# A change to a kernel

A Trainium2 kernel in raw Bass. Each change is traced through the code before it is run; then its result is given, and at the end why.

## The inputs

From the reference program:

~~~python
D_MODEL = 1024
BATCH = 1
SEQ = 512
DEPTH = 2
DEC_BATCH = 1
DEC_SEQ = 256
PAST_LEN = 128
HEAD_DIM = 64
N_ATT_HEADS = 8
N_KV_HEADS = 2
ATT_WIDTH = N_ATT_HEADS * HEAD_DIM
KV_WIDTH = N_KV_HEADS * HEAD_DIM
WINDOW = 128
BLOCK = 128
ROT_DIM = HEAD_DIM // 4
ROPE_THETA = 500000.0
MLSTM_WIDTH = D_MODEL - ATT_WIDTH
N_MLSTM_HEADS = 4
MLSTM_HEAD_DIM = MLSTM_WIDTH // N_MLSTM_HEADS
CHUNK = 128
CONV_WIDTH = 3
MIX_WIDTH = ATT_WIDTH + MLSTM_WIDTH
OFF_AQ = 0
OFF_AK = OFF_AQ + ATT_WIDTH
OFF_AV = OFF_AK + KV_WIDTH
OFF_MQ = OFF_AV + KV_WIDTH
OFF_MK = OFF_MQ + MLSTM_WIDTH
OFF_MV = OFF_MK + MLSTM_WIDTH
OFF_MO = OFF_MV + MLSTM_WIDTH
OFF_G = OFF_MO + MLSTM_WIDTH
N_GATE_COLS = 4 * N_MLSTM_HEADS
IN_WIDTH = OFF_G + N_GATE_COLS
N_MEM = 256
N_X_HEADS = 4
X_HEAD_DIM = D_MODEL // N_X_HEADS
N_EXPERTS = 16
N_GROUPS = 4
EXPERTS_PER_GROUP = N_EXPERTS // N_GROUPS
TOP_K = 2
D_FF_EXPERT = 512
MOE_BLOCK = 128
ALPHA = (2.0 * DEPTH) ** 0.25
BETA = (8.0 * DEPTH) ** -0.25
~~~

The reference program's inputs, by name, type and shape:

~~~text
x_prompt: float32 [1, 512, 1024]
x_sample: float32 [1, 256, 1024]
mem_prompt: float32 [1, 256, 1024]
mem_sample: float32 [1, 256, 1024]
w_in: float32 [2, 1024, 2832]
gate_bias: float32 [2, 16]
conv_w: float32 [2, 3, 1024]
conv_b: float32 [2, 1024]
attn_sink: float32 [2, 8]
attn_norm_g: float32 [2, 512]
mlstm_norm_g: float32 [2, 512]
w_out: float32 [2, 1024, 1024]
ln1_g: float32 [2, 1024]
ln1_b: float32 [2, 1024]
wq_mem: float32 [2, 1024, 1024]
wkv_mem: float32 [2, 1024, 2048]
wo_mem: float32 [2, 1024, 1024]
ln2_g: float32 [2, 1024]
ln2_b: float32 [2, 1024]
router_w: float32 [1024, 16]
router_bias: float32 [16]
w_gate: float32 [2, 16, 1024, 512]
w_up: float32 [2, 16, 1024, 512]
w_down: float32 [2, 16, 512, 1024]
ln3_g: float32 [2, 1024]
ln3_b: float32 [2, 1024]
~~~

## The kernel

This version passes the check below. Parts that the changes do not touch are left out, as marked.

~~~python
from contextlib import ExitStack
import numpy as np
import concourse.bass as bass
from concourse import mybir
F32 = mybir.dt.float32
F32R = mybir.dt.float32r
I32 = mybir.dt.int32
U32 = mybir.dt.uint32
ALU = mybir.AluOpType
ACT = mybir.ActivationFunctionType
AX = mybir.AxisListType
P = 128
DEPTH = 2
D = 1024
KD = D // P
SEQS = (512, 256)
T = sum(SEQS)
NC = T // P
# ... lines 19 to 25 left out
ATT = NH * HD
# ... lines 27 to 30 left out
HALF = ROT // 2
# ... lines 32 to 37 left out
XD = D // XH
NE = 16
GROUPS = 4
# ... lines 41 to 47 stand in the diff
FAR = 1.0e6
C_ID, C_STRICT, C_ONES, C_MASK = 0, 128, 256, 384
# ... lines 50 to 53 left out
C_FWD = C_SIN + NC * HALF
# ... lines 55 to 61 stand in the diff
SW_DIR = 1280
# ... lines 63 to 66 left out
Z_S, Z_PT = 0, GRP * 384
# ... lines 68 to 74 stand in the diff
    c[:, C_ONES:C_ONES + P] = 1.0
    c[:, C_MASK:C_MASK + P] = np.where(p[None, :] >= p[:, None], 0.0, NEG)
    c[:, C_MASK + 2 * P:C_MASK + 3 * P] = np.where(p[None, :] <= p[:, None], 0.0, NEG)
# ... lines 78 to 87 left out
    c[4:8, C_BWD] = 1.0
# ... lines 89 to 94 stand in the diff
          + [("v", c) for c in range(NC)] + [("o", c) for c in range(NC)])
# ... lines 96 to 99 left out
OUT_ORDER = ([("yt", c, 1) for c in range(4)] + [("wo", 0, 0), ("wo", 0, 1)] + [("yt", c, 1) for c in (4, 5)]
             + [("wo", c, h) for c in (1, 2) for h in range(2)] + [("mt", k) for k in range(KD)]
# ... lines 102 to 110 stand in the diff
    s = SEQ_OF[c]
    lo, hi = max(c - 1, BASE[s]), min(c + 1, BASE[s] + CHUNKS[s] - 1)
    return lo, hi - lo + 1, (lo - c + 1) * P
def tile_plan():
    place, used, turn = {}, [0] * 8, {}
    def add(key, banks):
        b = banks[turn.get(banks, 0) % len(banks)]
        turn[banks] = turn.get(banks, 0) + 1
        place[key] = (b, used[b])
        used[b] += 1
# ... lines 121 to 158 left out
    for key in OUT_ORDER:
        add(key, every)
    for keys in QUARTERS:
        for key in keys:
# ... lines 163 to 171 left out
    for i in range(12):
# ... lines 173 to 175 left out
        if i % 4 == 3:
            for m in range(4):
                add(("ox", i // 4, m), (3, 4))
            if i // 4:
                for c in (2 * (i // 4) - 2, 2 * (i // 4) - 1):
# ... lines 181 to 188 stand in the diff
            add(("xn", c, h), every)
    return place, before_experts
# ... lines 191 to 198 left out
UNIT = {name: n for n, (name, _) in enumerate(UNITS)}
AHEAD = SLOTS
assert DEPTH == 2 and [name for name, _ in UNITS[:AHEAD]] == ["kvg", "q", "mk"]
def build_program(nc, x_prompt, x_sample, mem_prompt, mem_sample, w_in, gate_bias, conv_w, conv_b, attn_sink,
# ... lines 203 to 210 stand in the diff
        def sem(name):
            s = ctx.enter_context(nc.semaphore(name))
            return s
        layer_sems = []
        def lsem(name):
            s = sem(name)
            layer_sems.append(s)
            return s
# ... lines 219 to 226 left out
        xT = xt_t[:, :].rearrange("p (k t) -> p k t", k=KD)
# ... lines 228 to 233 left out
        rrow = sb("running_max_rows", T)
        cst = sb("constants", C_ALL)
# ... lines 236 to 241 left out
        rbias = sb("router_bias_rows", NE)
        zn = sb("z_by_token", NC * 8)
# ... lines 244 to 249 stand in the diff
        one = cst[:, C_ONE:C_ONE + 1]
        def unit_view(name, cols, k=KD):
            s = UNIT[name] % SLOTS
            return ring[:, s * 4096:s * 4096 + k * cols].rearrange("p (k n) -> p k n", k=k)
# ... lines 254 to 284 left out
        xb = xt_t[:, 0:1024]
# ... lines 286 to 289 left out
        yb = xt_t[:, 3584:4608]
        zero_rows = y[:, NC - 1, ATT:D]
        r_at = [0]
        def rt(n, dt=F32):
            a = y_t[:, r_at[0]:r_at[0] + n]
# ... lines 295 to 310 stand in the diff
        router_loaded = sem("router_loaded")
        ahead = [sem(f"unit_loaded_ahead{n}") for n in range(AHEAD)]
        start_turned = sem("x_turned")
        start_left = sem("x_left_taken")
        start_right = sem("x_right_taken")
        zeros_made = sem("zeros_made")
        zeros_stored = sem("zeros_stored")
# ... lines 318 to 347 left out
        x_ready = lsem("x_ready")
# ... lines 349 to 357 stand in the diff
        d_loaded = lsem("down_weights_loaded")
        xT_filled = lsem("block_xT_filled")
# ... lines 360 to 373 left out
        y_stored = lsem("block_y_stored")
# ... lines 375 to 381 left out
        def tile_filled(eng, key):
            b, use = TILES[key]
            eng.wait_ge(filled[b], use + 1)
        def tile_drained(eng, key):
            b, use = TILES[key]
            eng.wait_ge(drained[b], use + 1)
        def bank_of(key):
            return banks[TILES[key][0]]
        def drain_sem(key):
            return drained[TILES[key][0]]
# ... lines 392 to 409 left out
        X_PARTS = ((0, 2), (2, 2), (4, 2))
# ... lines 411 to 417 stand in the diff
                load_ahead(sp, 0)
                sp.dma_start(rw_t[:, :].rearrange("p (k e) -> p k e", k=KD),
                             router_w.rearrange("(k p) e -> p k e", p=P)).then_inc(router_loaded, 16)
                sp.dma_start(rbias[:, :], router_bias.partition_broadcast(P)).then_inc(router_loaded, 16)
# ... lines 422 to 449 left out
        with nc.Fori(0, DEPTH) as l:
            with nc.Block() as block:
                @block.sync
                def _(sp):
# ... lines 454 to 469 left out
                    for n, (name, last) in enumerate(UNITS[AHEAD:], AHEAD):
                        load_unit(name, last, n)
# ... lines 472 to 497 stand in the diff
                    with sp.If(l < DEPTH - 1):
                        sp.wait_ge(ln_gained, 2)
                        sp.wait_ge(g_filled, n_blocks + 1)
                        sp.wait_ge(u_filled, n_blocks + 1)
                        sp.wait_ge(y_filled, 2 * n_blocks + 1)
# ... lines 503 to 509 left out
                def _(pool):
                    nc.gpsimd.memset(va[:, :, :, MD:MD + 1], 1.0).then_inc(ones_made, 1)
                    m = 0
                    for g, (h, s) in enumerate(ML_GROUPS):
                        for sc in range(CHUNKS[s]):
                            for d in range(2):
                                pool.wait_ge(d_exp, m + 1)
                                diag = dec[:, m // 2 % 2, d, 0:P] if d == 0 else dec[:, m // 2 % 2, d, sc * P:(sc + 1) * P]
                                sign = 1 if d == 0 else -1
# ... lines 519 to 533 stand in the diff
                    for c in range(NC):
                        for a in range(2):
                            nc.gpsimd.indirect_dma_start(
                                gath[:, a, c, :], None, slots_y[:, :],
                                bass.IndirectOffsetOnAxis(ap=slot_ids[:, a * NC + c:a * NC + c + 1].bitcast(U32), axis=0)).then_inc(gathered[c], 16)
                    pool.wait_ge(ln_rows_loaded[2], 32)
                    for c in range(NC):
                        pool.wait_ge(ln_scaled, c + 1)
                        nc.gpsimd.tensor_tensor(x[:, c, :], x[:, c, :], lnb, ALU.add).then_inc(x_out, 1)
                @block.scalar
                def _(act):
                    steps = [0]
                    def step(ins):
                        steps[0] += 1
                        ins.then_inc(act_done, 1)
                        act.wait_ge(act_done, steps[0])
                    signals = {}
                    def own(sem_):
                        signals[sem_.name] = signals.get(sem_.name, 0) + 1
                        act.wait_ge(sem_, signals[sem_.name])
# ... lines 554 to 593 left out
                    def stream_tile(key):
# ... lines 595 to 603 left out
                        elif key[0] == "v":
                            tile_filled(act, key)
                            nc.scalar.activation(va[:, key[1], :, 0:MD], bank_of(key)[:, :].rearrange("p (h d) -> p h d", h=MH),
                                                 ACT.Copy).then_inc(drain_sem(key), 1)
                            tile_drained(act, key)
# ... lines 609 to 615 stand in the diff
# ... lines 616 to 657 left out
                            tile_drained(act, ("rb", g, 0))
                            tile_drained(act, ("rb", g, 1))
# ... lines 660 to 781 left out
                    nc.scalar.activation(xpt[:, 2 * hp:2 * hp + 2, :, P:2 * P],
                                         bank_of(key)[:, :].rearrange("p (h m t) -> p h m t", h=2, m=MC),
                                         ACT.Copy).then_inc(drain_sem(key), 1)
# ... lines 785 to 798 stand in the diff
                    load_ln(2, ln3_g, ln3_b)
                    act.wait_ge(ids_ready, 1)
                    n_blocks = act.value_load(r_nbi[0:1, 0:1], min_val=1, max_val=BLOCKS)
                    act.sem_inc(g_ready, 1)
                    act.sem_inc(yl_ready, 1)
# ... lines 804 to 812 left out
                    with act.Fori(0, n_blocks) as b:
# ... lines 814 to 822 left out
                        act.wait_ge(y_stored, 16 * b + 16)
                        act.wait_ge(y_filled, 2 * b + 2)
# ... lines 825 to 831 stand in the diff
# ... lines 832 to 843 left out
                def _(dve):
                    steps = [0]
                    def step(ins):
                        steps[0] += 1
                        ins.then_inc(dve_done, 1)
                        dve.wait_ge(dve_done, steps[0])
                    signals = {}
                    def own(sem_):
                        signals[sem_.name] = signals.get(sem_.name, 0) + 1
                        dve.wait_ge(sem_, signals[sem_.name])
# ... lines 854 to 1009 left out
                    for g in range(10):
                        if g < 8:
                            h, s = ML_GROUPS[g]
                            n = CHUNKS[s]
                            for sc in range(n):
                                key = ("st", g, sc)
                                tile_filled(dve, key)
                                for d in range(2):
                                    dve.wait_ge(d_masked, m + 1)
                                    lo, hi = (sc, n) if d == 0 else (0, sc + 1)
                                    ins = v.tensor_tensor(sw_at(g, d, n, sc, lo, hi), bank_of(key)[:, lo * P:hi * P],
# ... lines 1021 to 1046 left out
                        if g >= 2:
# ... lines 1048 to 1051 left out
                            for t in range(CHUNKS[s]):
                                o_ = y[:, BASE[s] + t, ATT + h * MD:ATT + (h + 1) * MD]
                                ins = v.scalar_tensor_tensor(out=o_, in0=hsc[:, gg % 2, t, :], scalar=st[:, b + t:b + t + 1],
# ... lines 1055 to 1057 left out
                    def ln_stats(i, c):
                        o = 40 + 2 * (i % 2)
                        b = st[:, 70:82]
                        v.bn_stats(b[:, 0:6], x[:, c, 0:512])
                        step(v.bn_stats(b[:, 6:12], x[:, c, 512:D]))
                        v.bn_aggr(st[:, o:o + 2], b).then_inc(ln_var, 1)
                        own(ln_var)
                    def ln_apply(i, c):
                        o = 40 + 2 * (i % 2)
                        dve.wait_ge(ln_rows_loaded[i // NC], 32)
                        dve.wait_ge(ln_rstd, i + 1)
                        step(v.scalar_tensor_tensor(out=x[:, c, :], in0=x[:, c, :], scalar=st[:, o:o + 1], in1=lng,
                                                    op0=ALU.subtract, op1=ALU.mult))
# ... lines 1071 to 1084 stand in the diff
                        ln_apply(i, c)
                    def low_quarter(q):
                        dve.wait_ge(w_hi, q + 1)
                        hi, low = quarter_parts(q)
                        v.tensor_tensor(low, quarter_raw(q), hi.bitcast(F32), ALU.subtract).then_inc(w_lo, 1)
# ... lines 1090 to 1123 left out
                    for i in range(12):
# ... lines 1125 to 1127 left out
                        if i % 4 == 3:
                            cp = i // 4
                            for mm in (1, 3):
                                key = ("ox", cp, mm)
                                tile_filled(dve, key)
                                v.tensor_copy(xT[:, 2 * mm:2 * mm + 2, cp * 256:(cp + 1) * 256],
                                              bank_of(key)[:, :].rearrange("p (k t) -> p k t", k=2)).then_inc(drain_sem(key), 1)
                                tile_drained(dve, key)
# ... lines 1136 to 1152 stand in the diff
                        vi = val.rearrange("p (g i) -> p g i", i=4).unsqueeze(3).broadcast_to(four)
                        vj = val.rearrange("p (g j) -> p g j", j=4).unsqueeze(2).broadcast_to(four)
                        tri = cst[:, C_TRI:C_TRI + 16].rearrange("p (i j) -> p i j", i=4).unsqueeze(1).broadcast_to(four)
                        v.tensor_tensor(b1, vj, vi, ALU.is_gt)
                        step(v.tensor_tensor(b2, vj, vi, ALU.is_equal))
# ... lines 1158 to 1217 stand in the diff
                    n_blocks = dve.value_load(r_nbi[0:1, 0:1], min_val=1, max_val=BLOCKS)
                    dve.sem_inc(h_done, 1)
                    dve.sem_inc(yr_ready, 1)
# ... lines 1221 to 1243 left out
                def _(pe):
                    def take(key):
                        b, use = TILES[key]
                        if use:
                            pe.wait_ge(drained[b], use)
                        return banks[b]
                    def done(ins, key):
                        ins.then_inc(filled[TILES[key][0]], 1)
# ... lines 1252 to 1262 left out
                    def product(key, n, lhs, rhs, ks=KD):
                        ps = take(key)
                        for k in range(ks):
                            ins = pe.matmul(ps[:, 0:n], lhs(k), rhs(k), start=(k == 0), stop=(k == ks - 1))
                        done(ins, key)
# ... lines 1268 to 1460 left out
                    def cross_scores(i):
# ... lines 1462 to 1465 left out
                        for h in range(2):
                            for k in range(2):
                                j = 2 * (2 * hp + h) + k
# ... lines 1469 to 1481 stand in the diff
                        if i + 2 < 12:
# ... lines 1483 to 1485 left out
                        if i % 4 == 3:
# ... lines 1487 to 1499 left out
                            if cp:
# ... lines 1501 to 1503 left out
                                cross_out(2 * cp - 1)
                    for m in range(4):
# ... lines 1506 to 1540 stand in the diff
                    pe.sem_inc(u_filled, 1)
                    pe.sem_inc(y_filled, 1)
# ... lines 1543 to 1604 left out
def kernel(**inputs):
# ... lines 1606 to 1608 left out
    arrays, args = {}, []
    for name in _INS:
        a = np.ascontiguousarray(inputs[name])
# ... lines 1612 to 1618 stand in the diff
    return tuple(r.results[0][f"out_{i}"] for i in range(2))
~~~

## The check

Each version is built for the chip and then run in the instruction-level simulator with its race detector on. The run must end, and the outputs must be finite and agree with the reference within bounds. A version can fail by a data race, a semaphore race, a deadlock, NaN or inf, wrong values, a read of memory that it has not written, or a refusal by the build. The simulator fills memory that was never written with NaN and refuses most reads of bytes that still belong to an earlier tile.

## Change 1, to the kernel above

~~~diff
--- before.py
+++ after.py
@@ -41,7 +41,10 @@
 EPG = NE // GROUPS
 FF = 512
 BLOCKS = (2 * T - NE) // P + NE
-XBLOCKS = BLOCKS + 1
+XBLOCKS = BLOCKS + 2
+EXPERT_ROWS = T
+EXPERT_BLOCKS = EXPERT_ROWS // P
+ID_COLS = 16
 ALPHA = (2.0 * DEPTH) ** 0.25
 NEG = -1e30
 SLOTS = 3
@@ -55,7 +58,9 @@
 C_BWD, C_EPS_LN, C_EPS_RMS, C_ONE = C_FWD + 1, C_FWD + 2, C_FWD + 3, C_FWD + 4
 C_STEP = C_FWD + 5
 C_IOTA = C_STEP + NC
-C_ALL = C_IOTA + XBLOCKS
+C_BASE = C_IOTA + XBLOCKS
+C_ALL = C_BASE + NE
+C_ROWS = C_ALL + NC * ID_COLS
 M_QT, M_KT, M_KV, M_CONV = 0, 3072, 3840, 5376
 M_V = M_CONV + 8 * T
 M_ALL = M_V + NC * MH * (MD + 1)
@@ -68,7 +73,7 @@
 Z_R, Z_H = 0, 1024
 Z_ALL = 3080
 def constants():
-    c = np.zeros((P, C_ALL), np.float32)
+    c = np.zeros((P, C_ROWS), np.float32)
     p = np.arange(P)
     c[:, C_ID:C_ID + P] = np.eye(P)
     c[:, C_STRICT:C_STRICT + P] = p[:, None] < p[None, :]
@@ -89,6 +94,9 @@
     c[:, C_EPS_LN], c[:, C_EPS_RMS], c[:, C_ONE] = 1e-5, 1e-6, 1.0
     c[:, C_STEP:C_STEP + NC] = P * np.arange(NC)
     c[:, C_IOTA:C_IOTA + XBLOCKS] = np.arange(XBLOCKS)
+    c[:, C_BASE:C_BASE + NE] = EXPERT_ROWS * np.arange(NE)
+    tokens = (p[:, None] + P * np.arange(NC)[None, :]).astype(np.int32)
+    c[:, C_ALL:] = np.repeat(tokens, ID_COLS, axis=1).view(np.float32)
     return c
 GROUP_ORDER = [(c, n) for c in range(NC) for n in range(NKV)]
 STREAM = ([("cv", 4 + j, s) for j in range(4) for s in range(2)] + [("cv", j, s) for j in range(4) for s in range(2)]
@@ -102,9 +110,9 @@
              + [("wo", c, h) for c in range(3, NC) for h in range(2)])
 QUARTERS = [[("km", 2 * q), ("km", 2 * q + 1)] for q in range(4)] + [[("vm", q, 0), ("vm", q, 1)] for q in range(4)]
 ROUTER_PARTS = ((0, 4), (4, 1), (5, 1))
-ROUTER_ORDER = ([("wx", 4, 0), ("wx", 4, 1)] + [("x3", c, h) for c in (0, 1) for h in range(2)] + [("wx", 5, 0), ("wx", 5, 1)]
-                + [("x3", c, h) for c in (2, 3) for h in range(2)] + [("rl", 0)]
-                + [("x3", 4, 0), ("x3", 4, 1), ("rl", 1), ("x3", 5, 0), ("x3", 5, 1), ("rl", 2), ("rt",)])
+ROUTER_ORDER = ([("wx", 4, 0), ("wx", 4, 1)] + [("x3", c, h) for c in range(4) for h in range(2)] + [("rl", 0), ("wx", 5, 0),
+                ("x3", 4, 0), ("x3", 4, 1), ("rl", 1), ("rk", 0), ("wx", 5, 1), ("rk", 1), ("x3", 5, 0), ("x3", 5, 1),
+                ("rl", 2), ("rk", 2)])
 def slot_tiles(i):
     return STREAM[STARTS[i]:STARTS[i + 1]] if 0 <= i < 12 else []
 def keys_of(c):
@@ -181,8 +189,7 @@
                     for h in range(2):
                         add(("wx", c, h), (5, 6, 7))
     for key in ROUTER_ORDER:
-        add(key, {"wx": (5, 6, 7), "x3": (0, 1, 2, 3), "rl": (4, 5, 6), "rt": (7,)}[key[0]])
-    add(("rank",), (5,))
+        add(key, {"wx": (5, 6, 7), "x3": (0, 1, 2), "rl": (4,), "rk": (3,)}[key[0]])
     before_experts = list(used)
     for c in range(NC):
         for h in range(2):
@@ -203,8 +210,9 @@
                   attn_norm_g, mlstm_norm_g, w_out, ln1_g, ln1_b, wq_mem, wkv_mem, wo_mem, ln2_g, ln2_b,
                   router_w, router_bias, w_gate, w_up, w_down, ln3_g, ln3_b, consts, y_prompt, y_sample,
                   stop_after=None):
-    slots_x = nc.dram_tensor("slots_x", [XBLOCKS * P, D], F32).ap()
-    slots_y = nc.dram_tensor("slots_y", [XBLOCKS * P, D], F32).ap()
+    x_rows = nc.dram_tensor("x_rows", [T, D], F32).ap()
+    slot_tokens = nc.dram_tensor("slot_tokens", [NE * EXPERT_ROWS, ID_COLS], F32).ap()
+    slots_y = nc.dram_tensor("slots_y", [NE * EXPERT_ROWS, D], F32).ap()
     with ExitStack() as ctx:
         def sb(name, cols, dt=F32):
             return ctx.enter_context(nc.sbuf_tensor(name, [P, cols], dt))
@@ -244,6 +252,7 @@
         thr = sb("floor_by_token", NC * 8)
         cwb = sb("conv_taps", 32)
         st = sb("small", 120)
+        block_tokens = sb("block_tokens", ID_COLS)
         ident = cst[:, C_ID:C_ID + P]
         eps_ln = cst[:, C_EPS_LN:C_EPS_LN + 1]
         eps_rms = cst[:, C_EPS_RMS:C_EPS_RMS + 1]
@@ -295,16 +304,18 @@
             r_at[0] += n
             return a if dt == F32 else a.bitcast(dt)
         NS_ = NC * NE
-        r_s, r_sel, r_gs, r_m, r_w, r_t1, r_t2 = rt(NS_), rt(NS_), rt(24), rt(NS_), rt(NS_), rt(NS_), rt(NS_)
-        r_beat, r_beat2 = rt(384), rt(384)
+        r_s, r_sel, r_gs, r_m, r_w, r_t1 = rt(NS_), rt(NS_), rt(24), rt(NS_), rt(NS_), rt(NS_)
+        r_beat, r_beat2 = rt(256), rt(256)
         r_rank, r_gr, r_sum = rt(NS_), rt(24), rt(NC)
-        r_tot, r_cnt, r_nb, r_end, r_start, r_slot = rt(NS_), rt(NE), rt(NE), rt(NE), rt(NE), rt(NS_)
-        r_cmp, r_be, r_bei = rt(XBLOCKS * NE), rt(XBLOCKS), rt(XBLOCKS, I32)
+        r_before = rt(2 * NE)
+        r_nb, r_end, r_start, r_slot = rt(NE), rt(NE), rt(NE), rt(NS_)
+        r_cmp, r_cmp2 = rt(XBLOCKS * NE), rt(XBLOCKS * NE)
+        r_be, r_bei, r_first, r_row = rt(XBLOCKS), rt(XBLOCKS, I32), rt(XBLOCKS), rt(XBLOCKS, I32)
         r_nbi = rt(1, I32)
         r_slots, gw = rt(2 * NC), rt(2 * NC)
         slot_ids = rt(2 * NC, I32)
+        tokens = rrow[:, 0:NC * ID_COLS].rearrange("p (c n) -> p c n", c=NC)
         gath = mix[:, 0:2 * NC * D].rearrange("p (a c d) -> p a c d", a=2, c=NC)
-        scattered = sem("slots_scattered")
         gathered = [sem(f"outputs_gathered{c}") for c in range(NC)]
         consts_loaded = sem("constants_loaded")
         x_in = [sem(f"x_loaded{i}") for i in range(3)]
@@ -349,9 +360,16 @@
         xm_ready = lsem("cross_max_ready")
         xe_ready = lsem("cross_exp_ready")
         xp_ready = lsem("cross_probs_ready")
+        sig_ready = lsem("router_exp_ready")
         mask_ready = lsem("expert_mask_ready")
+        ids_loaded = lsem("block_tokens_loaded")
+        tokens_loaded = lsem("token_numbers_loaded")
         slots_ready = lsem("slots_ready")
         ids_ready = lsem("block_experts_ready")
+        scattered = lsem("slots_scattered")
+        x_saved = lsem("x_rows_saved")
+        gather_turn = lsem("block_gather_turn")
+        load_turn = lsem("block_tokens_turn")
         x_loaded = lsem("block_x_loaded")
         g_loaded = lsem("gate_weights_loaded")
         u_loaded = lsem("up_weights_loaded")
@@ -411,7 +429,7 @@
         with nc.Block() as start:
             @start.sync
             def _(sp):
-                sp.dma_start(cst[:, :], consts).then_inc(consts_loaded, 16)
+                sp.dma_start(cst[:, :], consts[:, 0:C_ALL]).then_inc(consts_loaded, 16)
                 xp_src = x_prompt[0].rearrange("(c p) d -> p c d", p=P)
                 for i, src in enumerate((xp_src[:, 0:2, :], xp_src[:, 2:4, :], x_sample[0].rearrange("(c p) d -> p c d", p=P))):
                     sp.dma_start(x[:, 2 * i:2 * i + 2, :], src).then_inc(x_in[i], 16)
@@ -472,26 +490,35 @@
                         if n == AHEAD + 1:
                             sp.wait_ge(zeros_made, 1)
                             with sp.If(l < 1):
-                                for slots in (slots_x, slots_y):
-                                    for h in range(2):
-                                        sp.dma_start(slots.rearrange("(b p) (h d) -> p b h d", p=P, h=2)[:, :, h, :],
-                                                     zero_rows.unsqueeze(1).broadcast_to([P, XBLOCKS, 512])).then_inc(zeros_stored, 16)
+                                each = NE * EXPERT_ROWS * ID_COLS // (P * 512)
+                                sp.dma_start(slot_tokens.rearrange("(p r) n -> p (r n)", p=P).rearrange("p (b n) -> p b n", b=each),
+                                             zero_rows.unsqueeze(1).broadcast_to([P, each, 512])).then_inc(zeros_stored, 16)
+                    tile_filled(sp, ("rb", 7, 1))
+                    sp.dma_start(rrow[:, 0:NC * ID_COLS], consts[:, C_ALL:C_ROWS]).then_inc(tokens_loaded, 16)
+                    for c in range(NC):
+                        sp.wait_ge(x_ready, NC + c + 1)
+                        sp.dma_start(x_rows[c * P:(c + 1) * P, :], x[:, c, :]).then_inc(x_saved, 16)
                     sp.wait_ge(ids_ready, 1)
                     n_blocks = sp.value_load(r_nbi[0:1, 0:1], min_val=1, max_val=BLOCKS)
                     tile_filled(sp, UNITS[-1][1])
-                    sp.wait_ge(scattered, l * (16 * 2 * NC) + 16 * 2 * NC)
-                    sp.dma_start(xb, slots_x[0:P, :]).then_inc(x_loaded, 16)
+                    sp.wait_ge(scattered, 16 * 2 * NC)
+                    by_block = slot_tokens.rearrange("(b p) n -> b p n", p=P)
+                    def load_tokens(at):
+                        row = sp.value_load(r_row[0:1, at], min_val=0, max_val=NE * EXPERT_BLOCKS - 1)
+                        sp.dma_start(block_tokens[:, :], by_block[row, :, :]).then_inc(ids_loaded, 16)
+                    load_tokens(slice(0, 1))
                     gs, us, ds = 2, 0, 1
                     with sp.Fori(0, n_blocks) as b:
                         e = sp.value_load(r_bei[0:1, bass.ds(b, 1)], min_val=0, max_val=NE - 1)
+                        sp.wait_ge(x_loaded, 16 * b + 16)
+                        sp.sem_inc(load_turn, 1)
+                        load_tokens(bass.ds(b + 1, 1))
                         wv = ring[:, gs * 4096:(gs + 1) * 4096].rearrange("p (k n) -> p k n", k=KD)
                         sp.wait_ge(g_filled, b + 1)
                         sp.dma_start(wv, w_gate[l, e].rearrange("(k p) n -> p k n", p=P)).then_inc(g_loaded, 16)
                         wv = ring[:, us * 4096:(us + 1) * 4096].rearrange("p (k n) -> p k n", k=KD)
                         sp.wait_ge(u_filled, b + 1)
                         sp.dma_start(wv, w_up[l, e].rearrange("(k p) n -> p k n", p=P)).then_inc(u_loaded, 16)
-                        sp.wait_ge(xT_filled, 2 * b + 2)
-                        sp.dma_start(xb, slots_x.rearrange("(b p) d -> b p d", p=P)[b + 1]).then_inc(x_loaded, 16)
                         wv = ring[:, ds * 4096:(ds + 1) * 4096].rearrange("p (k n) -> p k n", k=4)
                         sp.wait_ge(y_filled, 2 * b + 1)
                         sp.dma_start(wv, w_down[l, e].rearrange("(k p) n -> p k n", p=P)).then_inc(d_loaded, 16)
@@ -519,15 +546,29 @@
                                 nc.gpsimd.affine_select(out=diag, in_=diag, compare_op=ALU.is_ge, fill=0.0, base=0,
                                                         pattern=[[sign, P]], channel_multiplier=-sign).then_inc(d_masked, 1)
                                 m += 1
-                    pool.wait_ge(slots_ready, 1)
-                    pool.wait_ge(zeros_stored, 64)
-                    for a in range(2):
-                        for c in range(NC):
-                            nc.gpsimd.indirect_dma_start(
-                                slots_x[:, :], bass.IndirectOffsetOnAxis(ap=slot_ids[:, a * NC + c:a * NC + c + 1].bitcast(U32), axis=0),
-                                x[:, c, :], None).then_inc(scattered, 16)
+                    pool.wait_ge(zeros_stored, 16)
+                    pool.wait_ge(tokens_loaded, 16)
+                    for g, (c0, n) in enumerate(ROUTER_PARTS):
+                        pool.wait_ge(slots_ready, g + 1)
+                        for c in range(c0, c0 + n):
+                            for a in range(2):
+                                nc.gpsimd.indirect_dma_start(
+                                    slot_tokens[:, :], bass.IndirectOffsetOnAxis(ap=slot_ids[:, a * NC + c:a * NC + c + 1].bitcast(U32), axis=0),
+                                    tokens[:, c, :], None).then_inc(scattered, 16)
                     pool.wait_ge(ids_ready, 1)
                     n_blocks = pool.value_load(r_nbi[0:1, 0:1], min_val=1, max_val=BLOCKS)
+                    def gather_block():
+                        nc.gpsimd.indirect_dma_start(
+                            xb, None, x_rows[:, :],
+                            bass.IndirectOffsetOnAxis(ap=block_tokens[:, 0:1].bitcast(U32), axis=0)).then_inc(x_loaded, 16)
+                    pool.wait_ge(x_saved, 16 * NC)
+                    pool.wait_ge(ids_loaded, 16)
+                    gather_block()
+                    with pool.Fori(0, n_blocks) as b:
+                        pool.wait_ge(xT_filled, 2 * b + 2)
+                        pool.wait_ge(ids_loaded, 16 * b + 32)
+                        pool.sem_inc(gather_turn, 1)
+                        gather_block()
                     pool.wait_ge(y_stored, 16 * n_blocks + 16)
                     pool.sem_inc(all_stored, 1)
                     pool.wait_ge(all_stored, 1)
@@ -609,7 +650,7 @@
                         else:
                             tile_filled(act, key)
                             if key[1] == NC - 1:
-                                act.wait_ge(zeros_stored, 64)
+                                act.wait_ge(zeros_stored, 16)
                             nc.scalar.activation(y[:, key[1], ATT:D], bank_of(key)[:, :], ACT.Exp, scale=-1.0).then_inc(drain_sem(key), 1)
                             tile_drained(act, key)
                     def square_of(c):
@@ -785,14 +826,14 @@
                     tile_drained(act, key)
                     cross_tail(2)
                     for key in ROUTER_ORDER:
-                        if key[0] == "wx" and key[2] == 0:
+                        if key[0] == "wx" and key[2] == 1:
                             ln_scale(xl + key[1])
                         elif key[0] == "x3":
                             drain_turned(key, key[1], key[2])
                         elif key[0] == "rl":
                             c0, n = ROUTER_PARTS[key[1]]
                             tile_filled(act, key)
-                            nc.scalar.activation(rrow[0:NE, c0 * P:(c0 + n) * P], bank_of(key)[0:NE, 0:n * P], ACT.Exp,
+                            nc.scalar.activation(r_s[:, c0 * NE:(c0 + n) * NE], bank_of(key)[:, 0:n * NE], ACT.Exp,
                                                  scale=-1.0).then_inc(drain_sem(key), 1)
                             tile_drained(act, key)
                     act.wait_ge(x_ready, 2 * NC)
@@ -825,7 +866,8 @@
                         nc.scalar.activation(yb[:, 0:512], banks[5][:, :], ACT.Copy).then_inc(yl_ready, 1)
                         act.wait_ge(yl_ready, b + 2)
                         act.wait_ge(yr_ready, b + 2)
-                        act.dma_start(slots_y.rearrange("(b p) d -> b p d", p=P)[b], yb).then_inc(y_stored, 16)
+                        row = act.value_load(r_row[0:1, bass.ds(b, 1)], min_val=0, max_val=NE * EXPERT_BLOCKS - 1)
+                        act.dma_start(slots_y.rearrange("(b p) d -> b p d", p=P)[row], yb).then_inc(y_stored, 16)
                     act.preload_act_table_set("natural_log_exp_and_others")
                     for c in range(NC + 1):
                         if c < NC:
@@ -1071,14 +1113,16 @@
                         v.scalar_tensor_tensor(out=x[:, c, :], in0=x[:, c, :], scalar=st[:, o + 1:o + 2], in1=lnb,
                                                op0=ALU.mult, op1=ALU.add).then_inc(x_ready, 1)
                         own(x_ready)
+                    def residual_half(c, name, h):
+                        key = (name, c, h)
+                        tile_filled(dve, key)
+                        xh = x[:, c, 512 * h:512 * h + 512]
+                        v.scalar_tensor_tensor(out=xh, in0=xh, scalar=ALPHA, in1=bank_of(key)[:, :],
+                                               op0=ALU.mult, op1=ALU.add).then_inc(drain_sem(key), 1)
+                        tile_drained(dve, key)
                     def residual_ln(i, c, name):
                         for h in range(2):
-                            key = (name, c, h)
-                            tile_filled(dve, key)
-                            xh = x[:, c, 512 * h:512 * h + 512]
-                            v.scalar_tensor_tensor(out=xh, in0=xh, scalar=ALPHA, in1=bank_of(key)[:, :],
-                                                   op0=ALU.mult, op1=ALU.add).then_inc(drain_sem(key), 1)
-                            tile_drained(dve, key)
+                            residual_half(c, name, h)
                         tile_drained(dve, (name, c, 0))
                         tile_drained(dve, (name, c, 1))
                         ln_stats(i, c)
@@ -1136,17 +1180,12 @@
                             if cp:
                                 for c in (2 * cp - 2, 2 * cp - 1):
                                     residual_ln(NC + c, c, "wx")
-                    for c in (4, 5):
-                        residual_ln(NC + c, c, "wx")
-                    tile_filled(dve, ("rt",))
-                    v.tensor_scalar(r_s, bank_of(("rt",))[:, 0:NS_], 1.0, None, ALU.add).then_inc(drain_sem(("rt",)), 1)
-                    tile_drained(dve, ("rt",))
-                    step(v.reciprocal(r_s, r_s))
-                    def by_chunk(a):
-                        return a.rearrange("p (c e) -> p c e", c=NC)
-                    def to_chunks(a):
-                        return a.unsqueeze(1).broadcast_to([P, NC, NE])
-                    step(v.tensor_tensor(by_chunk(r_sel), by_chunk(r_s), to_chunks(rbias[:, :]), ALU.add))
+                    def part(a, c0, n, w=NE):
+                        return a[:, c0 * w:(c0 + n) * w]
+                    def by_chunk(a, n):
+                        return a.rearrange("p (c e) -> p c e", c=n)
+                    def to_chunks(a, n):
+                        return a.unsqueeze(1).broadcast_to([P, n, NE])
                     def ranks(val, n, out):
                         b1, b2 = (a[:, 0:n * 16].rearrange("p (g i j) -> p g i j", i=4, j=4) for a in (r_beat, r_beat2))
                         four = [P, n, 4, 4]
@@ -1158,60 +1197,94 @@
                         step(v.tensor_tensor(b2, b2, tri, ALU.mult))
                         step(v.tensor_tensor(b1, b1, b2, ALU.add))
                         step(v.tensor_reduce(out, b1, AX.X, ALU.add))
-                    ranks(r_sel, 24, r_rank)
-                    step(v.tensor_scalar(r_m, r_rank, 1.5, None, ALU.is_lt))
-                    step(v.tensor_tensor(r_t1, r_m, r_sel, ALU.mult))
-                    step(v.tensor_reduce(r_gs, r_t1.rearrange("p (g i) -> p g i", i=4), AX.X, ALU.add))
-                    ranks(r_gs, NC, r_gr)
-                    step(v.tensor_scalar(r_gr, r_gr, 0.5, None, ALU.is_lt))
-                    m_ = r_m.rearrange("p (g i) -> p g i", i=4)
-                    v.tensor_tensor(m_, m_, r_gr.unsqueeze(2).broadcast_to([P, 24, 4]), ALU.mult).then_inc(mask_ready, 1)
-                    own(mask_ready)
-                    dve.wait_ge(mask_ready, 1)
-                    key = ("rank",)
-                    tile_filled(dve, key)
-                    v.tensor_copy(r_slot, bank_of(key)[:, 0:NS_])
-                    v.tensor_copy(r_tot, bank_of(key)[:, NS_:2 * NS_]).then_inc(drain_sem(key), 1)
-                    tile_drained(dve, key)
-                    step(v.memset(r_cnt, 0.0))
-                    tile_drained(dve, key)
-                    for c in range(NC):
-                        sl = slice(c * NE, (c + 1) * NE)
-                        step(v.tensor_tensor(r_slot[:, sl], r_slot[:, sl], r_cnt, ALU.add))
-                        step(v.tensor_tensor(r_cnt, r_cnt, r_tot[:, sl], ALU.add))
+                    def choose(g):
+                        c0, n = ROUTER_PARTS[g]
+                        s_, sel, m_, rank = (part(a, c0, n) for a in (r_s, r_sel, r_m, r_rank))
+                        gs_, gr_ = part(r_gs, c0, n, GROUPS), part(r_gr, c0, n, GROUPS)
+                        t1 = r_t1[:, 0:n * NE]
+                        tile_drained(dve, ("rl", g))
+                        step(v.tensor_scalar(s_, s_, 1.0, None, ALU.add))
+                        step(v.reciprocal(s_, s_))
+                        step(v.tensor_tensor(by_chunk(sel, n), by_chunk(s_, n), to_chunks(rbias[:, :], n), ALU.add))
+                        ranks(sel, n * GROUPS, rank)
+                        step(v.scalar_tensor_tensor(out=t1, in0=rank, scalar=1.5, in1=sel, op0=ALU.is_lt, op1=ALU.mult))
+                        step(v.tensor_reduce(gs_, t1.rearrange("p (g i) -> p g i", i=4), AX.X, ALU.add))
+                        ranks(gs_, n, gr_)
+                        step(v.tensor_scalar(gr_, gr_, 0.5, None, ALU.is_lt))
+                        if g:
+                            before = r_before[:, 0:NE]
+                            if g == 1:
+                                v.tensor_reduce(before, part(r_m, 0, 4).rearrange("p (c e) -> p e c", c=4), AX.X, ALU.add)
+                            else:
+                                v.tensor_tensor(r_before[:, NE:2 * NE], before, part(r_m, 4, 1), ALU.add)
+                        v.scalar_tensor_tensor(out=m_.rearrange("p (g i) -> p g i", i=4), in0=rank.rearrange("p (g i) -> p g i", i=4),
+                                               scalar=1.5, in1=gr_.unsqueeze(2).broadcast_to([P, n * GROUPS, EPG]),
+                                               op0=ALU.is_lt, op1=ALU.mult).then_inc(mask_ready, 1)
+                        own(mask_ready)
+                    def place(g):
+                        c0, n = ROUTER_PARTS[g]
+                        key = ("rk", g)
+                        slot, m_, t1 = part(r_slot, c0, n), part(r_m, c0, n), r_t1[:, 0:n * NE]
+                        sa, sb_ = r_slots[:, c0:c0 + n], r_slots[:, NC + c0:NC + c0 + n]
+                        tile_filled(dve, key)
+                        if g == 2:
+                            v.tensor_copy(r_end, bank_of(key)[:, NE:2 * NE])
+                        v.tensor_tensor(by_chunk(slot, n), by_chunk(bank_of(key)[:, 0:n * NE], n),
+                                        to_chunks(cst[:, C_BASE:C_BASE + NE], n), ALU.add).then_inc(drain_sem(key), 1)
+                        tile_drained(dve, key)
+                        step(v.tensor_tensor(t1, slot, m_, ALU.mult))
+                        step(v.tensor_reduce(sb_, by_chunk(t1, n), AX.X, ALU.max))
+                        v.tensor_copy(slot_ids[:, NC + c0:NC + c0 + n], sb_)
+                        step(v.scalar_tensor_tensor(out=t1, in0=slot, scalar=FAR, in1=m_, op0=ALU.subtract, op1=ALU.mult))
+                        step(v.tensor_reduce(sa, by_chunk(t1, n), AX.X, ALU.min))
+                        step(v.tensor_scalar(sa, sa, FAR, None, ALU.add))
+                        v.tensor_copy(slot_ids[:, c0:c0 + n], sa).then_inc(slots_ready, 1)
+                        own(slots_ready)
+                    residual_ln(NC + 4, 4, "wx")
+                    choose(0)
+                    residual_half(5, "wx", 0)
+                    choose(1)
+                    place(0)
+                    residual_half(5, "wx", 1)
+                    tile_drained(dve, ("wx", 5, 0))
+                    tile_drained(dve, ("wx", 5, 1))
+                    ln_stats(NC + 5, 5)
+                    ln_apply(NC + 5, 5)
+                    place(1)
+                    choose(2)
+                    place(2)
                     cmp_ = r_cmp[:, 0:NE * NC].rearrange("p (e j) -> p e j", e=NE)
-                    step(v.tensor_tensor(cmp_, r_cnt.unsqueeze(2).broadcast_to([P, NE, NC]),
+                    step(v.tensor_tensor(cmp_, r_end.unsqueeze(2).broadcast_to([P, NE, NC]),
                                          cst[:, C_STEP:C_STEP + NC].unsqueeze(1).broadcast_to([P, NE, NC]), ALU.is_gt))
                     step(v.tensor_reduce(r_nb, cmp_, AX.X, ALU.add))
                     step(v.tensor_tensor_scan(r_end, cst[:, C_ONES:C_ONES + NE], r_nb, 0.0, ALU.mult, ALU.add))
                     step(v.tensor_tensor(r_start, r_end, r_nb, ALU.subtract))
-                    step(v.tensor_scalar(r_start, r_start, float(P), None, ALU.mult))
-                    step(v.tensor_tensor(by_chunk(r_slot), by_chunk(r_slot), to_chunks(r_start), ALU.add))
-                    sa, sb_ = r_slots[:, 0:NC], r_slots[:, NC:2 * NC]
-                    step(v.tensor_tensor(r_t1, r_slot, r_m, ALU.mult))
-                    step(v.tensor_reduce(sb_, by_chunk(r_t1), AX.X, ALU.max))
-                    step(v.tensor_scalar(r_t1, r_slot, FAR, None, ALU.subtract))
-                    step(v.tensor_tensor(r_t1, r_t1, r_m, ALU.mult))
-                    step(v.tensor_scalar(r_t1, r_t1, FAR, None, ALU.add))
-                    step(v.tensor_reduce(sa, by_chunk(r_t1), AX.X, ALU.min))
-                    v.tensor_copy(slot_ids, r_slots).then_inc(slots_ready, 1)
-                    cmp_ = r_cmp[:, :].rearrange("p (b e) -> p b e", e=NE)
+                    cmp_, cmp2 = (a[:, :].rearrange("p (b e) -> p b e", e=NE) for a in (r_cmp, r_cmp2))
                     shape = [P, XBLOCKS, NE]
-                    step(v.tensor_tensor(cmp_, cst[:, C_IOTA:C_IOTA + XBLOCKS].unsqueeze(2).broadcast_to(shape),
-                                         r_end.unsqueeze(1).broadcast_to(shape), ALU.is_ge))
-                    step(v.tensor_reduce(r_be, cmp_, AX.X, ALU.add))
-                    v.tensor_scalar(r_bei, r_be, float(NE - 1), None, ALU.min)
+                    block = cst[:, C_IOTA:C_IOTA + XBLOCKS]
+                    v.tensor_tensor(cmp_, block.unsqueeze(2).broadcast_to(shape), r_end.unsqueeze(1).broadcast_to(shape), ALU.is_ge)
+                    step(v.tensor_tensor(cmp2, block.unsqueeze(2).broadcast_to(shape),
+                                         r_start.unsqueeze(1).broadcast_to(shape), ALU.is_ge))
+                    v.tensor_reduce(r_be, cmp_, AX.X, ALU.add)
+                    step(v.tensor_tensor(cmp2, cmp2, r_start.unsqueeze(1).broadcast_to(shape), ALU.mult))
+                    v.tensor_scalar(r_be, r_be, float(NE - 1), None, ALU.min)
+                    step(v.tensor_reduce(r_first, cmp2, AX.X, ALU.max))
+                    step(v.tensor_tensor(r_first, block, r_first, ALU.subtract))
+                    step(v.tensor_scalar(r_first, r_first, float(EXPERT_BLOCKS - 1), None, ALU.min))
+                    v.tensor_copy(r_bei, r_be)
+                    v.scalar_tensor_tensor(out=r_row, in0=r_be, scalar=float(EXPERT_BLOCKS), in1=r_first, op0=ALU.mult, op1=ALU.add)
                     v.tensor_copy(r_nbi, r_end[:, NE - 1:NE]).then_inc(ids_ready, 1)
                     own(ids_ready)
+                    sa, sb_ = r_slots[:, 0:NC], r_slots[:, NC:2 * NC]
                     step(v.tensor_tensor(r_w, r_s, r_m, ALU.mult))
-                    step(v.tensor_reduce(r_sum, by_chunk(r_w), AX.X, ALU.add))
+                    step(v.tensor_reduce(r_sum, by_chunk(r_w, NC), AX.X, ALU.add))
                     step(v.reciprocal(r_sum, r_sum))
-                    step(v.tensor_tensor(by_chunk(r_w), by_chunk(r_w), r_sum.unsqueeze(2).broadcast_to([P, NC, NE]), ALU.mult))
+                    step(v.tensor_tensor(by_chunk(r_w, NC), by_chunk(r_w, NC), r_sum.unsqueeze(2).broadcast_to([P, NC, NE]), ALU.mult))
                     for a, s_ in ((0, sa), (1, sb_)):
-                        step(v.tensor_tensor(by_chunk(r_t1), by_chunk(r_slot), s_.unsqueeze(2).broadcast_to([P, NC, NE]), ALU.is_equal))
+                        step(v.tensor_tensor(by_chunk(r_t1, NC), by_chunk(r_slot, NC), s_.unsqueeze(2).broadcast_to([P, NC, NE]), ALU.is_equal))
                         step(v.tensor_tensor(r_t1, r_t1, r_w, ALU.mult))
-                        step(v.tensor_reduce(gw[:, a * NC:(a + 1) * NC], by_chunk(r_t1), AX.X, ALU.add))
-                    dve.wait_ge(scattered, l * (16 * 2 * NC) + 16 * 2 * NC)
+                        step(v.tensor_reduce(gw[:, a * NC:(a + 1) * NC], by_chunk(r_t1, NC), AX.X, ALU.add))
+                    dve.wait_ge(x_saved, 16 * NC)
                     for c in range(NC):
                         step(v.tensor_scalar(x[:, c, :], x[:, c, :], ALPHA, None, ALU.mult))
                     dve.wait_ge(ids_ready, 1)
@@ -1469,13 +1542,15 @@
                                 ins = pe.matmul(ps[:, h * NMEM:(h + 1) * NMEM], qx[:, j, c * P:(c + 1) * P],
                                                 km[:, j, mo:mo + NMEM], start=(k == 0), stop=(k == 1))
                         done(ins, key)
+                    w2 = [unit_view("wx0", 512), unit_view("wx1", 512)]
+                    def cross_half(c, h):
+                        product(("wx", c, h), 512, lambda k: xT[:, k, c * P:(c + 1) * P], lambda k: w2[h][:, k, :])
                     def cross_out(c):
                         if c == 0:
                             unit_ready("wx0")
                             unit_ready("wx1")
-                        w2 = [unit_view("wx0", 512), unit_view("wx1", 512)]
                         for h in range(2):
-                            product(("wx", c, h), 512, lambda k: xT[:, k, c * P:(c + 1) * P], lambda k: w2[h][:, k, :])
+                            cross_half(c, h)
                     cross_scores(0)
                     cross_scores(1)
                     for i in range(12):
@@ -1506,35 +1581,46 @@
                         tile_drained(pe, ("ox", 2, m))
                     pe.wait_ge(router_loaded, 32)
                     rw = rw_t[:, :].rearrange("p (k e) -> p k e", k=KD)
+                    strict, ones = cst[:, C_STRICT:C_STRICT + P], cst[:, C_ONES:C_ONES + P]
+                    def mask(c):
+                        return r_m[:, c * NE:(c + 1) * NE]
                     for key in ROUTER_ORDER:
                         if key[0] == "wx":
-                            if key[2] == 0:
-                                cross_out(key[1])
+                            cross_half(key[1], key[2])
                         elif key[0] == "x3":
                             _, c, h = key
                             pe.wait_ge(x_ready, NC + c + 1)
                             turn4(key, lambda k: x[:, c, (4 * h + k) * P:(4 * h + k + 1) * P])
                         elif key[0] == "rl":
                             c0, n = ROUTER_PARTS[key[1]]
+                            ps = take(key)
                             for c in range(c0, c0 + n):
                                 for h in range(2):
                                     tile_drained(pe, ("x3", c, h))
-                            ps = take(key)
-                            for k in range(KD):
-                                ins = pe.matmul(ps[0:NE, 0:n * P], rw[:, k, :], xT[:, k, c0 * P:(c0 + n) * P],
-                                                start=(k == 0), stop=(k == KD - 1))
+                                for k in range(KD):
+                                    ins = pe.matmul(ps[:, (c - c0) * NE:(c - c0 + 1) * NE], xT[:, k, c * P:(c + 1) * P], rw[:, k, :],
+                                                    start=(k == 0), stop=(k == KD - 1))
                             done(ins, key)
                         else:
-                            for i in range(3):
-                                tile_drained(pe, ("rl", i))
+                            g = key[1]
+                            c0, n = ROUTER_PARTS[g]
+                            pe.wait_ge(mask_ready, g + 1)
                             ps = take(key)
-                            for c in range(NC):
-                                ins = pe.transpose(ps[:, c * NE:(c + 1) * NE], rrow[0:NE, c * P:(c + 1) * P], ident[0:NE, 0:NE])
+                            for c in range(c0, c0 + n):
+                                out = ps[:, (c - c0) * NE:(c - c0 + 1) * NE]
+                                if g == 0:
+                                    ins = pe.matmul(out, strict, mask(c), start=True, stop=(c == 0))
+                                    for q in range(c):
+                                        ins = pe.matmul(out, ones, mask(q), start=False, stop=(q == c - 1))
+                                else:
+                                    before = r_before[:, (g - 1) * NE:g * NE]
+                                    pe.matmul(out, strict, mask(c), start=True, stop=False)
+                                    ins = pe.matmul(out, ones, before, start=False, stop=True)
+                            if g == 2:
+                                out = ps[:, NE:2 * NE]
+                                pe.matmul(out, ones, before, start=True, stop=False)
+                                ins = pe.matmul(out, ones, mask(NC - 1), start=False, stop=True)
                             done(ins, key)
-                    pe.wait_ge(mask_ready, 1)
-                    ps = take(("rank",))
-                    pe.matmul(ps[:, 0:NS_], cst[:, C_STRICT:C_STRICT + P], r_m, start=True, stop=True)
-                    done(pe.matmul(ps[:, NS_:2 * NS_], cst[:, C_ONES:C_ONES + P], r_m, start=True, stop=True), ("rank",))
                     pe.wait_ge(ids_ready, 1)
                     n_blocks = pe.value_load(r_nbi[0:1, 0:1], min_val=1, max_val=BLOCKS)
                     pe.sem_inc(g_filled, 1)
@@ -1612,7 +1698,7 @@
         arrays[f"in_{name}"] = a
         args.append(nc.dram_tensor(f"in_{name}", a.shape, mybir.dt.from_np(a.dtype), kind="ExternalInput").ap())
     arrays["in_consts"] = constants()
-    args.append(nc.dram_tensor("in_consts", [P, C_ALL], F32, kind="ExternalInput").ap())
+    args.append(nc.dram_tensor("in_consts", [P, C_ROWS], F32, kind="ExternalInput").ap())
     outs = [nc.dram_tensor(f"out_{i}", [1, n, D], F32, kind="ExternalOutput").ap() for i, n in enumerate(SEQS)]
     build_program(nc, *args, *outs)
     r = _run(nc, [arrays], core_ids=[0])
~~~

### Trace

1. Hunks in order.
- Constants: `XBLOCKS` 28→29 (`BLOCKS` = (1536−16)//128+16 = 27), `EXPERT_ROWS` 768, `EXPERT_BLOCKS` 6, `ID_COLS` 16.
- `C_BASE`, `C_ROWS`; `constants()` gains expert bases and int32 token numbers.
- `ROUTER_ORDER` reordered; banks: x3 (0,1,2), rl 4, rk 3, wx (5,6,7).
- DRAM: `x_rows`, `slot_tokens`, larger `slots_y`; SBUF `block_tokens`.
- `rt` scratch in `y_t` re-laid; `tokens` aliases `rrow`; `scattered` becomes a layer semaphore; new `ids_loaded`, `tokens_loaded`, `x_saved`, `gather_turn`, `load_turn`, `sig_ready`.
- Start: `consts[:, 0:C_ALL]`.
- SP: zeroes `slot_tokens` only, loads tokens, saves `x`, `load_tokens`; `xb` loads removed.
- Pool: scatter of token numbers per part, gather loop into `xb`.
- ACT: `zeros_stored` 16, `ln_scale` moved to half 1, exp into `r_s`, `y` stored at `r_row`.
- DVE: `residual_half`, `choose`, `place`, block tables, `x_saved` wait.
- PE: `cross_half`, transposed router product, rank matmuls.
- Host: `C_ROWS`.

2. Zero fill. `each` = 16·768·16/(128·512) = 3; destination [128, 3, 512], one DMA, `zeros_stored` 16, matching both waits of 16. `slots_y` is no longer zeroed. The final gather reads only `slot_ids` rows: slot e·768+rank lies in row-block 6e+rank//128, and expert e has `r_nb` = ceil(count/128) blocks, each stored whole. Every gathered row is written. In layer 1 unused `slot_tokens` rows hold older token numbers, all below 768, so the gather stays in bounds.

3. PSUM banks and cross-engine order. Can the new order deadlock?
- PE: wx40, wx41, x3(0..3), rl0, wx50, x3(4), rl1, rk0, wx51, rk1, x3(5), rl2, rk2.
- DVE: residual_ln(4), choose0, half(5,0), choose1, place0, half(5,1), ln(5), place1, choose2, place2.
- ACT: `ln_scale` 4 at wx41, drains x3(0..3), exp rl0, drains x3(4), exp rl1, `ln_scale` 5 at wx51, drains x3(5), exp rl2.
rk0 needs `mask_ready` 1 from choose0, which needs rl0 drained: earlier on both. rk1 takes bank 3 after place0 and `mask_ready` 2; both precede half(5,1) on DVE. wx51 comes before rk1 on PE. x3(5) needs `x_ready` 12 from ln(5), which needs wx51 and `ln_scale` 5. rk2 needs place1 and choose2, which needs rl2. No cycle. Within `ROUTER_ORDER`, bank 3 is drained by DVE only for rk keys, bank 4 by ACT only for rl keys.

4. Accumulation groups. rl0 writes four 16-column groups into bank 4, each `start=(k == 0)` to `stop`, one closed before the next opens. The Trainium skill, "PSUM — Partial Sum Buffer", states that a start clears the bits and not the data, so closed groups keep their sums. rk0: c=0 one matmul; c=3 strict plus three `ones` matmuls. rk2: columns 0:16, then 16:32. Sequential again, sound. `before` for g=2 is chunks 0–3 plus chunk 4; totals add `mask(5)`: all 768 tokens counted.

5. DVE neighbours without `step`. The Trainium skill, "VectorE: DVE Perf Modes", warns that a same-engine read after write needs a semaphore.
- choose: the `before` write is followed by the `mask_ready` instruction and `own`; later readers come after that wait.
- place: `tensor_copy(slot_ids…, sb_)` follows a stepped reduce; the next instruction writes `t1`, whose last reader was stepped. `r_end` copy is followed by the drain instruction and `tile_drained`.
- Tables: `cmp_` write, then stepped `cmp2`, then reduce of `cmp_`: a wait lies between. `r_be` reduce, stepped mult, `min` on `r_be`: covered. `r_first` steps lie before `tensor_copy(r_bei, r_be)` and the `r_row` instruction. `cmp_` overwrites `r_cmp` after the stepped `r_nb` reduce.
Each pair has a wait on the same or a later DVE instruction.

6. Block tables. With `r_nb` = 1,0,2: `r_end` 1,1,3; `r_start` 0,1,1. Block 1: `r_be` = 2, max start ≤ 1 is 1, row 12. Block 2: row 13. Past the end: `r_be` 15, `r_first` ≤ 5, row ≤ 95 = `max_val`. Index b+1 ≤ 27 < 29. `slot − FAR` is exact in fp32; unselected entries give 0, so `min` picks the smaller slot. Values hold.

7. Scratch aliasing. ACT now writes `r_s` in `y_t` at rl0, after `wo` work in layer order; `rrow` is overwritten after `tile_filled(sp, ("rb", 7, 1))`. The other readers of `rrow` and `y_t` are left out, so nothing is concluded from them. DVE scales `x` after `x_saved` 96; PE's x3 reads of `x` precede rk2, which DVE has waited on.

8. `block_tokens` and `xb`. SP trip b waits `x_loaded` ≥ 16b+16 (gather b landed) before overwriting `block_tokens`. Pool trip b waits `xT_filled` ≥ 2b+2 and `ids_loaded` ≥ 16b+32 before gather b+1. First gather: `xb` is `xt_t[:, 0:1024]`, last read by rl2, ordered through `ids_ready`. `ids_loaded`: load b+2 needs gather b+1, which follows Pool's wait at 16b+32. One DMA in flight at a time.

9. `x_loaded` waiters. Increments: gather 0 →16, gather 1 →32, and so on. PE's wait is left out, but gather b+1 follows `xT_filled` 2b+2. The new waiter is SP at 16b+16. Does gather b+1 follow it? It needs `ids_loaded` 16b+32, from the load SP issues after that wait. Ordered.

10. The last trip, n = `n_blocks`, b = n−1. SP issues load n (`ids_loaded` → 16n+16), which Pool waits on. Pool then issues gather n, `x_loaded` → 16n+16, writing `xb`. Who waits on it? SP's last wait is 16(n−1)+16 = 16n. Pool goes on to `y_stored` ≥ 16n+16 and never waits on `x_loaded`. The old code also had an extra load per loop: `slots_x[b + 1]` at b = n−1 with the same final count 16n+16, so a closing wait of that value may sit in left-out lines (503–509, 1543–1604). The count is unchanged by the change, so such a line still holds. What is new is the source: gather n reads `x_rows` and `block_tokens`, rewritten only in the next layer. With the count unchanged, no printed line shows a fault here; it remains unclosed on the page.

11. `scattered` and `x_saved`. `scattered` reaches 12·16 = 192 per layer; SP waits 192, and as a layer semaphore its clearing follows that wait. `x_saved` 96 is waited by Pool and DVE; only full counts are used. Layer 1 scatters into `slot_tokens` after all layer 0 loads, each waited by Pool. Within a layer slots are unique, but the twelve scatters name the whole tensor with no wait on `scattered` between them; the replaced scatters had that shape too, and rows are disjoint.

12. Legality. SP holds three `value_load` results plus loop registers; the Trainium skill does not say what limit applies. `r_row` is an int32 output from small exact floats. The `slot` add has one PSUM input. `block_tokens[:, 0:1]` is 4-byte aligned. `sig_ready` is unused; five more semaphores net. SBUF grows by under 200 bytes per partition; `rt` total is about 2300 columns, inside `y_t`, and it ends below `zero_rows`.

13. Weighing. No printed line yields a certain fault. The riskiest new access is the overwrite of `block_tokens` in `load_tokens(bass.ds(b + 1, 1))` against the gather reading it, closed by `sp.wait_ge(x_loaded, 16 * b + 16)`. Residual risks are a data race at the `rrow` token load, then the trailing gather, then a build refusal. The forecast is a pass.

Verdict before the run: it passes the check (chance of passing: 57 in 100).

### Result

The version failed with a semaphore race.

~~~text
SemaphoreRace: Pool (I-6833) drains, which waits for semaphore $177 slots_scattered to reach 384, the software DGE's count for the DMAs it queued on it, but the semaphore is at 192 after being decremented or cleared without a dma_reset: on hardware Pool is still waiting (dma_reset the semaphore before clearing it).
~~~

## Trying a fix

The message says that Pool drains and waits for `slots_scattered` to reach 384, while the semaphore is at 192 after a clear without `dma_reset`. Pool queues 2·6 scatters of 16, so 192 a layer and 384 over two; the software DGE's count ran on. The line `scattered = lsem("slots_scattered")` set this off: it joins `layer_sems`, which are likely cleared between layers. A repair has to leave every semaphore that Pool's DMAs increment uncleared and wait cumulatively. `x_loaded` has the same slip, since `gather_block` now increments it from Pool. Its count, 16·(n_blocks + 1), varies by layer, and its PE waiter is left out. So the gathers need an uncleared semaphore, a persistent block total, and a relay by `sem_inc`, which keeps `x_loaded` a layer semaphore for its waiters.

~~~diff
--- before.py
+++ after.py
@@ -60,5 +60,6 @@
 C_IOTA = C_STEP + NC
 C_BASE = C_IOTA + XBLOCKS
-C_ALL = C_BASE + NE
+C_DONE = C_BASE + NE
+C_ALL = C_DONE + 1
 C_ROWS = C_ALL + NC * ID_COLS
 M_QT, M_KT, M_KV, M_CONV = 0, 3072, 3840, 5376
@@ -317,4 +318,6 @@
         tokens = rrow[:, 0:NC * ID_COLS].rearrange("p (c n) -> p c n", c=NC)
         gath = mix[:, 0:2 * NC * D].rearrange("p (a c d) -> p a c d", a=2, c=NC)
+        scattered = sem("slots_scattered")
+        rows_gathered = sem("block_rows_gathered")
         gathered = [sem(f"outputs_gathered{c}") for c in range(NC)]
         consts_loaded = sem("constants_loaded")
@@ -367,5 +370,5 @@
         slots_ready = lsem("slots_ready")
         ids_ready = lsem("block_experts_ready")
-        scattered = lsem("slots_scattered")
+        blocks_counted = lsem("blocks_counted")
         x_saved = lsem("x_rows_saved")
         gather_turn = lsem("block_gather_turn")
@@ -502,5 +505,5 @@
                     n_blocks = sp.value_load(r_nbi[0:1, 0:1], min_val=1, max_val=BLOCKS)
                     tile_filled(sp, UNITS[-1][1])
-                    sp.wait_ge(scattered, 16 * 2 * NC)
+                    sp.wait_ge(scattered, l * (16 * 2 * NC) + 16 * 2 * NC)
                     by_block = slot_tokens.rearrange("(b p) n -> b p n", p=P)
                     def load_tokens(at):
@@ -558,16 +561,22 @@
                     pool.wait_ge(ids_ready, 1)
                     n_blocks = pool.value_load(r_nbi[0:1, 0:1], min_val=1, max_val=BLOCKS)
-                    def gather_block():
+                    total = cst[:, C_DONE:C_DONE + 1].bitcast(I32)
+                    blocks_before = pool.value_load(total[0:1, 0:1], min_val=0, max_val=BLOCKS * (DEPTH - 1))
+                    def gather_block(count):
                         nc.gpsimd.indirect_dma_start(
                             xb, None, x_rows[:, :],
-                            bass.IndirectOffsetOnAxis(ap=block_tokens[:, 0:1].bitcast(U32), axis=0)).then_inc(x_loaded, 16)
+                            bass.IndirectOffsetOnAxis(ap=block_tokens[:, 0:1].bitcast(U32), axis=0)).then_inc(rows_gathered, 16)
+                        pool.wait_ge(rows_gathered, 16 * blocks_before + l * 16 + count)
+                        pool.sem_inc(x_loaded, 16)
                     pool.wait_ge(x_saved, 16 * NC)
                     pool.wait_ge(ids_loaded, 16)
-                    gather_block()
+                    gather_block(16)
                     with pool.Fori(0, n_blocks) as b:
                         pool.wait_ge(xT_filled, 2 * b + 2)
                         pool.wait_ge(ids_loaded, 16 * b + 32)
                         pool.sem_inc(gather_turn, 1)
-                        gather_block()
+                        gather_block(16 * b + 32)
+                    nc.gpsimd.tensor_tensor(total, total, r_nbi, ALU.add).then_inc(blocks_counted, 1)
+                    pool.wait_ge(blocks_counted, 1)
                     pool.wait_ge(y_stored, 16 * n_blocks + 16)
                     pool.sem_inc(all_stored, 1)
~~~

`slots_scattered` now runs to 384 and SP waits for 192, then 384. Layer 1's gathers count from 16·(blocks of layer 0 + 1), held in a column of `cst` that `constants()` leaves zero; every gather, the trailing one included, is waited for before its relay. New risks are a wait value built from three registers, `sem_inc` by 16, the integer add on Pool, one more column and two more semaphores. An unrelated fault may still have been hidden. Chance of passing: 66 in 100.

The patched version was refused by the build.

~~~text
AssertionError: ran out of SBUF while allocating tensor block_tokens (dt.float32[128, 16]); need 64B, have 32B (base=229312, top=229344)
  line 1712, in kernel: build_program(nc, *args, *outs)
  line 256, in build_program: block_tokens = sb("block_tokens", ID_COLS)
  line 219, in sb: return ctx.enter_context(nc.sbuf_tensor(name, [P, cols], dt))
~~~

### A second try, on top of the first

The first try's patch fell short: the build stopped before any semaphore was checked, so its cause is neither confirmed nor refuted. The message says that `block_tokens`, 16 columns or 64 bytes, finds only 32 bytes between base 229312 and top 229344. Without the added column `C_DONE`, the full version was built and reached the simulator, so `block_tokens` fitted. The one 4-byte column likely pushed `constants` over a 32-byte step, since two semaphores take no SBUF. A repair has to give back 32 bytes. Of `block_tokens`, only column 0 is read, by `block_tokens[:, 0:1]`. Eight columns need 32 bytes and fit exactly. `ID_COLS` itself must stay 16: with 8, `each` would no longer be a whole 3 but 1.5 rounded down, leaving rows of `slot_tokens` unzeroed.

~~~diff
--- before.py
+++ after.py
@@ -254,5 +254,5 @@
         cwb = sb("conv_taps", 32)
         st = sb("small", 120)
-        block_tokens = sb("block_tokens", ID_COLS)
+        block_tokens = sb("block_tokens", ID_COLS // 2)
         ident = cst[:, C_ID:C_ID + P]
         eps_ln = cst[:, C_EPS_LN:C_EPS_LN + 1]
@@ -509,5 +509,5 @@
                     def load_tokens(at):
                         row = sp.value_load(r_row[0:1, at], min_val=0, max_val=NE * EXPERT_BLOCKS - 1)
-                        sp.dma_start(block_tokens[:, :], by_block[row, :, :]).then_inc(ids_loaded, 16)
+                        sp.dma_start(block_tokens[:, :], by_block[row, :, 0:ID_COLS // 2]).then_inc(ids_loaded, 16)
                     load_tokens(slice(0, 1))
                     gs, us, ds = 2, 0, 1
~~~

The tensor now ends at 229312 + 32 = 229344, the same top as the space reported, and the load takes the first 8 of 16 columns of each row, the token number among them. Any tensor allocated after `block_tokens` would fail, but the full version left no room for one either. What stays untested is the first patch: the three-term wait value, `sem_inc` by 16, the add on Pool, and any fault behind the semaphore race. Chance of passing: 66 in 100.

The patched version passed the check.

The pass shows that the first try's patch, once it fits SBUF, cures the race; it was not run on a chip. That `x_loaded` had the same slip was not run alone, and the clearing lines were guessed. "A repair has to leave every semaphore … uncleared" is false: the message offers `dma_reset`. The second try's reason for keeping `ID_COLS` at 16 is wrong in its outcome: with 8, `each` would be 1 and the destination's 768-column row would not match the 512 columns of `zero_rows`, so the two shapes of the DMA would differ instead of rows staying unzeroed. Pool now waits for each gather. Inside the loop it did so already, since `ids_loaded` reaches 16b+32 only after SP's wait for gather b.

## Why change 1 failed

The rule comes from the first message: the software DGE counts the DMAs that Pool queued on a semaphore, a Pool drain waits for that count, and a clear without `dma_reset` leaves the count standing. Before the change `scattered` was a plain `sem` with an `l` term in its waits, so the semaphore and the count rose together. That a chip's Pool would still be waiting is the message's word; no chip run is shown.

The trace in hindsight. Step 11 went wrong: "SP waits 192, and as a layer semaphore its clearing follows that wait." It checked only the explicit waiter and assumed that a semaphore fed by Pool-issued DMAs can be cleared like any other. The printed code showed a pattern against this: both semaphores on Pool's printed DMAs, `scattered` and `gathered[c]`, were plain `sem`, while the per-layer `g_loaded`, `x_loaded` and `y_stored` were fed from SP or ACT. Steps 9 and 10 counted `x_loaded` without asking what its move to Pool's queue meant for the clear.

Two counts in step 12 are off: six semaphores are new, not five, and the `rt` total is 2399 columns, not about 2300. Step 12 also put the SBUF growth under 200 bytes without a figure for the space left; the first try's build showed that the change had left less than one more column needed.

Step 13 forecast a pass, and its residual risks hold no semaphore race. Of the two accesses it listed, the patched version leaves the `rrow` token load as it was and passes; it adds a wait for the trailing gather, so its pass does not tell whether that gather was safe without one.

To carry over. When a change makes a semaphore that Pool-issued DMAs increment per-layer, or moves the DMAs that increment a per-layer semaphore onto Pool, check that a `dma_reset` of that semaphore precedes its clear, or keep it uncleared with cumulative waits, and compare the DGE's running count with the semaphore value in the second layer.
